# A change to a kernel

A Trainium2 kernel in Tile. Each change is traced through the code before it is run; then its result is given, and at the end why.

## The inputs

From the reference program:

~~~python
D_MODEL = 1024
BATCH = 1
SEQ = 512
DEPTH = 1
N_META = 16
HEAD_DIM = 64
SWA_Q_HEADS = D_MODEL // (2 * HEAD_DIM)
SWA_KV_HEADS = max(SWA_Q_HEADS // 4, 1)
SWA_GROUP = SWA_Q_HEADS // SWA_KV_HEADS
FOX_HEADS = D_MODEL // (2 * HEAD_DIM)
SWA_Q_W = SWA_Q_HEADS * HEAD_DIM
SWA_KV_W = SWA_KV_HEADS * HEAD_DIM
FOX_W = FOX_HEADS * HEAD_DIM
D_MIX = SWA_Q_W + FOX_W
OFF_QA = SWA_Q_W
OFF_KA = OFF_QA + SWA_KV_W
OFF_VA = OFF_KA + SWA_KV_W
OFF_QB = OFF_VA + FOX_W
OFF_KB = OFF_QB + FOX_W
OFF_VB = OFF_KB + FOX_W
D_PROJ = OFF_VB + FOX_HEADS
WINDOW = 128
BLOCK = 128
N_BUCKETS = 32
MAX_DISTANCE = 128
D_FF = -(-8 * D_MODEL // (3 * 256)) * 256
EPS = 1e-6
NEG_INF = -1e30
CHUNK = 64
A_HEADS = 8
A_DK = 128
A_DV = 128
A_QK = A_HEADS * A_DK
A_V = A_HEADS * A_DV
CONV_W = 4
CONV_CH = 2 * A_QK + A_V
B_HEADS = 8
B_DK = 128
B_DV = 128
B_K = B_HEADS * B_DK
B_V = B_HEADS * B_DV
IN_SPLITS = (A_QK, A_QK, A_V, A_HEADS, A_HEADS, A_V, B_K, B_V, B_K, B_V, D_MODEL, D_MODEL)
def setup_inputs(seed=0):
    out = dict(first_inputs(seed))
    for name, value in second_inputs(seed + 1).items():
        if name != "x":
            out[name + "_2"] = value
    return out
def setup_inputs(seed=0):
    import zlib
    import numpy as np
    out = dict(_drawn_inputs(seed))
    spreads = {}
    factors = {'sinks': 8.0,
     'norm1_2': 4.811,
     'a_onorm_2': 19.729,
     'b_lower_bound_2': 31.036,
     'b_onorm_2': 64.0,
     'norm2_2': 30.224,
     'final_norm_2': 8.08}
    for name, (base, spread) in spreads.items():
        noise = np.random.default_rng([zlib.crc32(name.encode()), seed]).standard_normal(out[name].shape)
        drawn = base * np.exp(spread * noise) if base else spread * noise
        out[name] = jnp.asarray(drawn.astype(out[name].dtype))
    for name, factor in factors.items():
        out[name] = (out[name] * factor).astype(out[name].dtype)
    return out
~~~

## The kernel

This version passes the check below. Parts that the changes do not touch are left out, as marked.

~~~python
from contextlib import ExitStack
import numpy as np
import concourse.bass as bass
import concourse.tile as tile
from concourse import mybir
from concourse._compat import with_exitstack
F32 = mybir.dt.float32
F32R = mybir.dt.float32r
BF16 = mybir.dt.bfloat16
I32 = mybir.dt.int32
U32 = mybir.dt.uint32
U8 = mybir.dt.uint8
AF = mybir.ActivationFunctionType
OP = mybir.AluOpType
AX = mybir.AxisListType
PSUM = bass.MemoryType.PSUM
P = 128
T = 512
NB = 4
D = 1024
KC = 8
NM = 16
TE = T + NM
# ... lines 24 to 49 left out
PROJ1 = [("qa", 0), ("qa", 1), ("qb", 0), ("kb", 0), ("qb", 1), ("kb", 1), ("qa", 2), ("qa", 3), ("qb", 2), ("kb", 2), ("qb", 3), ("kb", 3)]
# ... lines 51 to 138 left out
def act(n, table=None):
    return ("A", 190 + n * 0.833, table) if table else ("A", 190 + n * 0.833)
def vec(n):
    return ("D", 70 + n / 0.96)
def pool(n):
    return ("G", 120 + 2 * n)
pool_ = pool
def mm32(n, k=1):
    return ("P", k * 1.68 * max(n, 128))
def mm32h(m, k=1):
    return ("P", k * 1.68 * m)
def mmr(n, k=3):
    return ("P", k * 0.425 * n)
# ... lines 152 to 158 left out
class Stream:
    def __init__(self, b):
        self.b, self.items, self.raw, self.out = b, [], {}, {}
    def add(self, key, src, w, eng="D"):
        self.items.append((key, src, w, eng))
    def loads(self):
        b = self.b
        for key, src, w, _ in self.items:
            yield "acq", "raw"
            self.raw[key] = b.t(b.wp, [P, 1024], F32, tag="raw", bufs=RAW)[:, :w]
            b.nc.sync.dma_start(self.raw[key], src)
            yield "spawn", g_dma(P * w * 4, ("raw", key))
    def splits(self):
        b = self.b
        for key, src, w, eng in self.items:
# ... lines 174 to 178 left out
            b.nc.scalar.copy(hi, raw)
            yield vec(w) if eng == "D" else pool(w)
            (b.nc.vector if eng == "D" else b.nc.gpsimd).tensor_sub(lo, raw, hi.bitcast(F32))
# ... lines 182 to 186 left out
class Builder:
    def __init__(self, ctx, tc, ins, outs, dump=None):
# ... lines 189 to 194 left out
        self.ps = ctx.enter_context(tc.tile_pool(name="ps", bufs=8, space=PSUM, reuse_waits="tile"))
# ... lines 196 to 199 left out
        self.d.tokens(raw=RAW, w=WBUF, pj=2, m=6, hg=0)
# ... lines 201 to 211 left out
    def pool(self, stack, name, bufs=1, side=None):
        return stack.enter_context(self.tc.tile_pool(name=name, bufs=bufs, side=side, reuse_waits="tile"))
# ... lines 214 to 219 left out
    def bank(self):
        return self.t(self.ps, [P, 512], F32, tag="bk")
# ... lines 222 to 237 left out
    def weights(self, upto):
        i, add = self.i, self.W.add
        if upto in (1, 99):
            for ci in range(2):
                for k0, n in V1:
                    add(("v", ci, k0), i["w_in_v"][ci][:, 320 * k0:320 * (k0 + n)], 320 * n, "G" if ci == 0 else "D")
            add("f", i["w_in_f"], 64)
            add("ka", i["w_in_s"][4], D)
            for nm, j in PROJ1:
                add((nm, j), i["w_in_s"][j + {"qa": 0, "qb": 5, "kb": 9}[nm]], D)
# ... lines 248 to 276 left out
    def split(self, raw, hi, lo):
        self.nc.scalar.copy(hi, raw)
# ... lines 279 to 289 left out
    def g_mm(self, hT, w, ps):
        nc = self.nc
        for kc in range(0, KC, 2):
            yield mmr(sum(c for _, _, c in ps), 6)
            for k in (kc, kc + 1):
                a = [t_[:, k * P:(k + 1) * P] for t_ in w]
                for p, o, c in ps:
# ... lines 297 to 323 left out
    def rsqrt(self, out, ss, n, part=None):
        nc, np_ = self.nc, ss.shape[0]
        v = self.t(self.sm, [P, 2], F32, tag="rsq")[:np_]
        ev = self.uid("rsq")
        def g_half():
            yield vec(1)
            if part is None:
                nc.vector.tensor_scalar(v[:, 0:1], ss, -0.5 / n, -0.5 * EPS, OP.mult, OP.add)
            else:
                nc.vector.scalar_tensor_tensor(v[:, 0:1], ss, -0.5 / n, part[:, 1:2], OP.mult, OP.add)
# ... lines 334 to 336 left out
        nc.scalar.activation(out, ss, AF.Ln, scale=1.0 / n, bias=self.eps[:np_] if part is None else part[:, 0:1])
        yield act(1, "le")
        nc.scalar.activation(out, out, AF.Exp, scale=-0.5)
        yield "wait", ev
        yield vec(250)
        nc.vector.scalar_tensor_tensor(v[:, 1:2], out, v[:, 0:1], out, OP.mult, OP.mult)
        nc.vector.scalar_tensor_tensor(out, v[:, 1:2], 1.5, out, OP.add, OP.mult)
    def rs_part(self, part, ss, n):
        yield vec(100)
        self.nc.vector.tensor_scalar(part[:, 0:1], ss, 1.0 / n, EPS, OP.mult, OP.add)
        self.nc.vector.tensor_scalar(part[:, 1:2], ss, -0.5 / n, -0.5 * EPS, OP.mult, OP.add)
    def g_part(self, eng, fn, n, ev):
        yield {"A": act, "D": vec, "G": pool}[eng](n)
        fn({"A": self.nc.scalar, "D": self.nc.vector, "G": self.nc.gpsimd}[eng])
        yield "set", ev
    def g_norm(self, pool_, xb, grow, hT, c0, ev, bufs, np_=P, keep=None, eng="D", free=None, part=None):
# ... lines 353 to 363 left out
            yield "spawn", self.g_part("G", lambda e: e.tensor_mul(y[:, 512:], xb[:, 512:], g2), 512, (ev, "xg"))
# ... lines 365 to 370 left out
        if eng == "G":
            yield "wait", (ev, "xg")
            second = lambda e: e.activation(y[:, 512:], y[:, 512:], AF.Copy, scale=ss[:, 1:2])
        else:
            second = lambda e: e.scalar_tensor_tensor(y[:, 512:], xb[:, 512:], ss[:, 1:2], g2, OP.mult, OP.mult)
        yield "spawn", self.g_part("A" if eng == "G" else "D", second, 512, (ev, "y")), 1
        yield vec(512)
        nc.vector.scalar_tensor_tensor(y[:, :512], xb[:, :512], ss[:, 1:2], grow[:np_, :512], OP.mult, OP.mult)
        for half in range(2):
# ... lines 380 to 383 left out
            yield "acq", "pj"
# ... lines 385 to 390 left out
            nc.scalar.copy(h, p)
            yield vec(4 * np_)
            nc.vector.tensor_sub(l, p, h.bitcast(F32))
            yield "rel", "pj"
        yield "set", ev
    def row(self, pool, name, n=D):
        src = self.i[name]
        tl = pool.tile([P, n], F32, name="row_" + name, tag="row_" + name)
        self.nc.sync.dma_start(tl, bass.AP(tensor=src.tensor, offset=src.offset, ap=[[0, P], [1, n]]))
        return tl
    def g_out_proj(self, name, act, c0, n, outs, free=None):
        def mm(p, c, b, wt, u):
            self.mm3(p, act(c, b), [t_[:, u * 512:(u + 1) * 512] for t_ in wt], c == c0, c == c0 + n - 1)
        for half in range(2):
            ps, held = [None] * NB, []
            for c, k in chunk_pairs(c0, n):
                wt = yield from self.W.get((name, half, c))
                if half and c >= c0 + n - 2 * HELD:
                    held.append((c, k, wt))
                    continue
                for u in range(k):
                    yield "wait", (name, c + u)
                    for b in range(NB):
                        if ps[b] is None:
                            yield "acq", "m"
                            ps[b] = self.bank()
                        yield mmr(512)
                        mm(ps[b], c + u, b, wt, u)
                yield "rel", "w"
            for b in range(NB):
                for c, k, wt in held:
                    yield mmr(512, 3 * k)
                    for u in range(k):
                        mm(ps[b], c + u, b, wt, u)
                    if b == NB - 1:
                        yield "rel", "w"
                yield "spawn", outs[half](b, ps[b]), 2 + BP * b
        yield "set", (name, "done")
    def residual(self, pool, post, src, pre, hT, ev, part=None):
# ... lines 430 to 434 left out
        def half_in(b, p, half):
            c = slice(half * 512, (half + 1) * 512)
# ... lines 437 to 456 left out
        def half0(b, p):
            yield ("A", 0, "le")
# ... lines 459 to 462 left out
        def fetch(b):
            xo[b] = self.t(pool, [P, D], F32, tag="pres", bufs=2)
            yield "dma", 4 * P * D
            nc.sync.dma_start(xo[b], src(b))
            yield "set", (ev, "src", b)
        def done(b, p):
# ... lines 469 to 471 left out
            yield "wait", (ev, "src", b)
# ... lines 473 to 476 left out
            def add(e, c):
                e.scalar_tensor_tensor(o[:, c], y[:, b, c], ss[:, b, 4:5], o[:, c], OP.mult, OP.add)
                nc.sync.dma_start(self.xd[:, b, c], o[:, c])
            yield "spawn", self.g_part("D", lambda e: add(e, slice(512, D)), 512, ((ev, b), "o"))
            yield vec(512)
            add(nc.vector, slice(0, 512))
# ... lines 483 to 485 left out
            if b < 2:
                if b:
                    yield "wait", (ev, "src", 2)
                yield from fetch(b + 2)
        return half0, done
    def g_evac(self, eng, fn, n, tag, ev=None):
        yield act(n) if eng == "A" else vec(n)
        fn()
        if tag:
            yield "rel", tag
        if ev:
            yield "set", ev
    def log1pexp_neg_abs(self, pool_, z, np_, n, tag):
        nc = self.nc
        tl = lambda s: self.t(pool_, [np_, n], F32, tag=tag + s, bufs=1)
        e, u, c, l = tl("e"), tl("u"), tl("c"), tl("l")
        yield vec(n)
        nc.vector.scalar_tensor_tensor(e, z, -1.0, z, OP.mult, OP.max)
        yield act(n, "le")
        nc.scalar.activation(e, e, AF.Exp, scale=-1.0)
        yield vec(2 * n)
        nc.vector.tensor_scalar(u, e, 1.0, None, OP.add)
        nc.vector.scalar_tensor_tensor(c, u, -1.0, e, OP.add, OP.subtract)
# ... lines 509 to 515 left out
    def block1(self, s2):
# ... lines 517 to 520 left out
        with ExitStack() as s1:
# ... lines 522 to 534 left out
            def part(c, p):
                yield act(T)
                nc.scalar.copy(mh[0][:, c, :], p)
# ... lines 538 to 543 left out
            d.add(self.move("m", "pj", 2), 0)
# ... lines 545 to 552 left out
        with ExitStack() as s1:
# ... lines 554 to 557 left out
            keep = lambda half: lambda b, p: self.g_evac("A", lambda: nc.scalar.copy(part[:, b, half * 512:(half + 1) * 512], p), 512, "m")
# ... lines 559 to 568 left out
    def g_ffn(self, hT, ff):
        nc, i = self.nc, self.i
        at = {}
        def g_ff(j):
# ... lines 573 to 585 left out
            nc.scalar.copy(hi, sg)
# ... lines 587 to 604 left out
                yield "rel", "ff"
    def attention(self, mix, xin):
        nc, tc, i, d = self.nc, self.tc, self.i, self.d
        with ExitStack() as sa:
            d.tokens(xb=XB)
            pa = self.pool(sa, "b1a")
            tl = lambda shape, name, dt=F32: pa.tile(shape, dt, name=name, tag=name)
            fz = tl([8, TE], "fz")
            hT = self.normed(TE)
            with ExitStack() as sx:
                px = self.pool(sx, "b1x")
                rows = []
                def grow():
                    if not rows:
                        rows.append(self.row(px, "ln_pre_mix"))
                    return rows[0]
# ... lines 621 to 628 stand in the diff
                vm = tl([64, 3, 256], "vm")
                cmask = tl([P, P], "cmask", BF16)
                nc.gpsimd.memset(cmask, 0.0)
                nc.gpsimd.affine_select(out=cmask, in_=cmask, compare_op=OP.is_ge, fill=NEG, base=0, pattern=[[-1, P]], channel_multiplier=1)
                def fill():
                    yield "wait", ("n1", 3)
                    for t_, v_ in ((vm, 0.0), (qb[64:66], 1.0), (kb[64:66], 1.0)):
                        yield pool(1700)
                        nc.gpsimd.memset(t_, v_)
                    yield "set", "filled"
                d.add(fill(), 6)
                d.add(self.W.splits(), 6)
                d.add(self.W.loads(), 7)
                d.add(self.g_proj1(hT, fz, qa, ka, qb, kb, v, vm), 5)
                for b in range(NB + 1):
                    d.run(until=("n1", b))
            with ExitStack() as s:
                d.add(self.g_forget(self.pool(s, "b1f"), fz, qb, kb), 2)
                self.aw = pw = self.pool(s, "swa")
                sink = pw.tile([P, 2, 2, 2], F32, name="sink", tag="sink")
                src = i["sinks_p"]
                nc.sync.dma_start(sink.rearrange("p a b c -> p (a b c)"), bass.AP(tensor=src.tensor, offset=src.offset, ap=[[0, P], [1, 8]]))
                d.tokens(att=ATT, bias=5, ssc=4, fsc=3, two=1, pT=4)
                d.add(self.g_swa(sink.rearrange("p a b c -> p a (b c)"), qa, ka, v, vm, mix), 3)
                d.add(self.g_fox(cmask, qb, kb, v, vm, mix), 4)
# ... lines 654 to 657 left out
    def g_load_norm(self, pool_, src, grow, hT, c0, np_, ev, keep=None, put=None):
# ... lines 659 to 661 left out
        self.nc.sync.dma_start(xb, src)
# ... lines 663 to 667 left out
        yield from self.g_norm(pool_, xb, g, hT, c0, ev, 2, np_, keep, free="xb")
    def g_proj1(self, hT, fz, qa, ka, qb, kb, v, vm):
        nc, i, W = self.nc, self.i, self.W
        HS = ((0, NM + 2 * P), (NM + 2 * P, 2 * P))
        blk = lambda b: (P, NM + b * P) if b < NB else (NM, 0)
        def part(w, k0, n, b, ps, ci):
            np_, c0 = blk(b)
            yield "wait", ("n1", b)
            if ps[b] is None:
                yield "acq", "m"
                ps[b] = self.bank()
            yield mmr(320, 3 * n)
            for u in range(n):
                kc = k0 + u
                self.mm3(ps[b][:np_, :320], [t_[:, kc, c0:c0 + np_] for t_ in hT],
                         [t_[:, u * 320:(u + 1) * 320] for t_ in w], kc == 0, kc == KC - 1)
        for ci in range(2):
            ps, ws = [None] * (NB + 1), {}
            if ci == 0:
                for b in range(NB - 1):
                    for k0, n in V1:
                        if k0 not in ws:
                            ws[k0] = yield from W.get(("v", ci, k0))
                        yield from part(ws[k0], k0, n, b, ps, ci)
            for k0, n in V1:
                w = ws.get(k0) or (yield from W.get(("v", ci, k0)))
                for b in range(NB + 1) if ci else (NB - 1, NB):
                    yield from part(w, k0, n, b, ps, ci)
                yield "rel", "w"
            for b in range(NB + 1):
                np_ = P if b < NB else NM
                yield "spawn", self.g_evac("D", lambda b=b, ci=ci, np_=np_, p=ps[b]: nc.vector.tensor_copy(
# ... lines 700 to 704 left out
        for u, (o, c) in enumerate(HS):
            yield "acq", "pj"
            p = self.bank()[:8, :c]
            yield mmr(c, 24)
            for kc in range(KC):
                self.mm3(p, [t_[:, kc * 8:(kc + 1) * 8] for t_ in w], [h[:, kc, o:o + c] for h in hT], kc == 0, kc == KC - 1)
            yield "spawn", self.g_evac("A", lambda p=p, o=o, c=c: nc.scalar.activation(fz[:, o:o + c], p, AF.Identity, bias=bf), c, "pj",
                                       ("fz", u)), 2
        yield "rel", "w"
        def halves(k):
            w = yield from W.get(k)
            yield "acq", "pj"
            yield "acq", "pj"
            ps = [self.bank() for _ in HS]
            yield from self.g_mm(hT, w, [(p[:, :c], o, c) for p, (o, c) in zip(ps, HS)])
            yield "rel", "w"
            return ps
        for k in ["ka"] + [(nm, j) for nm, j in PROJ1]:
# ... lines 723 to 739 stand in the diff
                ps = yield from halves(k)
                for u, (o, c) in enumerate(HS):
                    def evk(p=ps[u], j=j, o=o, c=c):
                        for hf in range(2):
                            nc.vector.tensor_copy(kb[0:64, 2 * j + hf, o:o + c], p[64 * hf:64 * hf + 64, :c])
                    yield "spawn", self.g_evac("D", evk, 2 * c, "pj", ("kb", j, u)), 2
                continue
            w = yield from W.get(k)
            yield "acq", "pj"
            p = self.bank()
# ... lines 750 to 762 stand in the diff
        yield "wait", "filled"
        yield "dma", 10000
        for g in range(3):
            for hh in range(4):
                c = 64 * (hh % 2) if g == 0 else P + 256 * (g - 1) + 64 * hh
                self.nc.sync.dma_start(vm[NM * hh:NM * (hh + 1), g, 64 * hh:64 * hh + 64], v[:NM, NB, c:c + 64])
        yield "set", "vm"
    def g_forget(self, pg, fz, qb, kb):
        nc = self.nc
        for u in range(2):
            yield "wait", ("fz", u)
        l, (e, cum, ncum) = yield from self.log1pexp_neg_abs(pg, fz, 8, TE, "ls")
        yield vec(5 * TE)
        nc.vector.scalar_tensor_tensor(fz, fz, 0.0, l, OP.min, OP.subtract)
        nc.vector.tensor_tensor_scan(cum, self.one[:8, :].to_broadcast([8, TE]), fz, 0.0, OP.mult, OP.add)
        nc.vector.tensor_scalar(ncum, cum, -1.0, None, OP.mult)
# ... lines 779 to 781 left out
        nc.sync.dma_start(qb[64:65, :, :], cum[:, NM:])
        nc.sync.dma_start(kb[65:66, :, :], ncum)
        yield "set", ("cum",)
    def g_heads(self, ev, g, b, heads, v, vm, mix, sink=None):
# ... lines 786 to 789 left out
        pm = self.t(pw, [P, 4, NM], F32, tag="pm", bufs=ATT + 1)
        begun = []
        yield "fork", [f(st, pm, (po[:, 64 * hh:64 * hh + 64], begun)) for hh, f in enumerate(heads)]
# ... lines 793 to 798 left out
        nc.scalar.copy(mT, p)
        yield "rel", "m"
        yield vec(300)
        if sink is not None:
            nc.vector.tensor_add(st[:, 3], sink, st[:, 0])
            yield act(4, "le")
            nc.scalar.activation(st[:, 2], st[:, 3], AF.Exp)
            yield vec(100)
        if sink is not None or b == NB - 1:
            nc.vector.tensor_add(st[:, 1], st[:, 1], st[:, 2])
        nc.vector.reciprocal(st[:, 4], st[:, 1])
        yield "wait", "vm"
        yield mm32(256)
        nc.tensor.matmul(po, mT, vm, start=False, stop=True)
        yield vec(256)
        nc.vector.tensor_tensor(mix.rearrange("p (h c) -> p h c", c=64), po.rearrange("p (h c) -> p h c", c=64),
                                st[:, 4, :, None].to_broadcast([P, 4, 64]), OP.mult)
        yield "rel", "m"
        yield "rel", "att"
# ... lines 818 to 825 stand in the diff
            bt = []
            for hh in range(4):
                yield "wait", ("qa", 2 * g + hh // 2)
                yield "acq", "bias"
                t_ = self.t(self.aw, [P, 416], F32, tag="bias", bufs=5)
                bt.append(t_)
                yield "dma", P * 416 * 4
                nc.sync.dma_start(t_, i["swa_bias"][4 * (hh % 2) + 2 * g + hh // 2])
            for b in range(NB):
                yield "acq", "att"
                heads = [lambda st, pm, po, hh=hh, b=b, g=g: self.g_swa1(bt[hh], b, g, hh, qa, ka, v, sink, st, pm, po) for hh in range(4)]
                yield "spawn", self.g_heads("swa", g, b, heads, v, vm[:, 0], mix[:, b, 256 * g:256 * g + 256], sink[:, g])
            for hh in range(4):
                for b in range(NB):
                    yield "wait", ("swb", g, hh, b)
                yield "rel", "bias"
    def g_swa1(self, bt, b, g, hh, qa, ka, v, sink, st, pm, po):
        nc, pw = self.nc, self.aw
        k0 = 64 * (hh % 2)
        w = 2 * P if b else P
# ... lines 846 to 853 stand in the diff
        nc.vector.tensor_add(sc[:, :n], ps[:, :n], bt[:, :272] if b else bt[:, 272:416])
        nc.vector.reduce_max(st[:, 0, hh:hh + 1], sc[:, :n], axis=AX.X)
        nc.vector.tensor_scalar(st[:, 0, hh:hh + 1], st[:, 0, hh:hh + 1], sink[:, g, hh:hh + 1], -1.0, OP.max, OP.mult)
        yield "rel", "m"
        yield "set", ("swb", g, hh, b)
        yield act(n, "le")
        nc.scalar.activation(sc[:, :n], sc[:, :n], AF.Exp, bias=st[:, 0, hh:hh + 1], accum_out=st[:, 1, hh:hh + 1])
        yield from self.g_pv(sc, NM, w // P, "ssc", v, b + 1 - w // P, slice(k0, k0 + 64), pm[:, hh], po, "A")
    def g_pv(self, sc, c0, nb, tok, v, b0, vc, pm, po, eng):
        nc = self.nc
        yield pool(NM)
        nc.gpsimd.tensor_copy(pm, sc[:, :NM])
        yield "acq", "m"
        p = self.bank()
        yield mmt(nb)
        for j in range(nb):
# ... lines 870 to 873 left out
        if eng == "A":
            yield act(nb * P)
            nc.scalar.copy(pT, p[:, :nb * P])
# ... lines 877 to 885 left out
    def g_fox(self, cmask, qb, kb, v, vm, mix):
# ... lines 887 to 889 left out
        for g in range(2):
            for j in (2 * g, 2 * g + 1):
                yield "wait", ("qb", j)
                for u in range(2):
                    yield "wait", ("kb", j, u)
            for b in range(NB):
                yield "acq", "att"
                heads = [lambda st, pm, po, hh=hh, b=b, g=g: self.g_fox1(cmask, b, 4 * g + hh, hh, qb, kb, v, st, pm, po) for hh in range(4)]
                yield "spawn", self.g_heads("fox", g, b, heads, v, vm[:, 1 + g], mix[:, b, 512 + 256 * g:768 + 256 * g])
    def g_fox1(self, cmask, b, h, hh, qb, kb, v, st, pm, po):
        nc, pw = self.nc, self.aw
        n = NM + P * (b + 1)
        q = qb[:, h, b * P:(b + 1) * P]
# ... lines 903 to 908 left out
        parts = [(banks[0], 0, n - P), (banks[1], n - P, P)] if two else [(banks[0], 0, n)]
        yield mm32(n, 1 + two * 0.1)
        for u, (p, o, c) in enumerate(parts):
            own = u == len(parts) - 1
# ... lines 913 to 916 left out
        for u, (p, o, c) in enumerate(parts):
            nc.vector.reduce_max(st[:, u * 3, hh:hh + 1], p[:, :c], axis=AX.X, negate=True)
        if two:
            nc.vector.tensor_tensor(st[:, 0, hh:hh + 1], st[:, 0, hh:hh + 1], st[:, 3, hh:hh + 1], OP.min)
# ... lines 921 to 923 left out
        for u, (p, o, c) in enumerate(parts):
            nc.scalar.activation(sc[:, o:o + c], p[:, :c], AF.Exp, bias=st[:, 0, hh:hh + 1], accum_out=st[:, 1 + u, hh:hh + 1])
# ... lines 926 to 929 left out
        yield from self.g_pv(sc, NM, b + 1, "fsc", v, 0, slice(P + 64 * h, P + 64 * h + 64), pm[:, hh], po, "AD"[h % 2])
    def block2_setup(self, s):
        nc, i = self.nc, self.i
        k = self.b2 = self.pool(s, "b2")
        tl = lambda shape, name, dt=F32: k.tile(shape, dt, name=name, tag=name)
# ... lines 935 to 955 left out
        idb = self.ident[:64, None, :].to_broadcast([64, NB, P])
# ... lines 957 to 965 left out
    def g_gates(self, hT):
        nc, i, k = self.nc, self.i, self.b2
        tl = lambda shape, name, dt=F32: k.tile(shape, dt, name=name, tag=name)
# ... lines 969 to 983 left out
        nc.vector.tensor_scalar(self.lb1, self.lb, -1.0, 1.0, OP.mult, OP.add)
        nc.vector.tensor_scalar(al, al, -1.0, None, OP.mult)
# ... lines 986 to 990 left out
        nc.vector.tensor_add(z, p[:, :, 8:16], dtb[:, None, :].to_broadcast([P, NB, 8]))
# ... lines 992 to 998 left out
        nc.vector.tensor_mul(la, z, al[:, None, :].to_broadcast([P, NB, 8]))
# ... lines 1000 to 1004 left out
        yield mm32(P, 3)
# ... lines 1006 to 1019 left out
        yield mm32(P, 4)
# ... lines 1021 to 1027 left out
    def block2_begin(self):
        self.front, self.gate = {}, {}
        self.d.tokens(nr=1, hnr=1, gt=2, **{"f" + nm: self.bufs(nm) for nm in self.NAMES})
        self.d.add(self.g_proj2(self.hT), 8)
    NAMES = ("q", "k", "v", "ga", "f", "bq", "gb", "vT")
    def bufs(self, nm):
        return 1 if nm == "vT" else 3 if nm in FR3 else 2
    def g_proj2(self, hT):
# ... lines 1036 to 1039 left out
        yield from self.g_tiles(hT, keys[:3], "pj", "n3", out)
# ... lines 1041 to 1043 left out
        yield mmr(T, 24)
# ... lines 1045 to 1048 left out
        yield from self.g_tiles(hT, keys[3:], "pj", "n3", out, 0)
        keys = [("gate", j, u) for j in range(KC) for u in range(2)]
        names = iter(self.NAMES[:7] * 2 + ("vT", "sig"))
        for k in keys:
            nm = next(names)
            yield "acq", "gt" if nm == "sig" else "f" + nm
            w = yield from self.W.get(k)
            yield "acq", "pj"
# ... lines 1057 to 1059 left out
            yield "spawn", self.g_gate(k, nm, p), 2
        yield "set", "proj2"
    def g_ba(self, p):
# ... lines 1063 to 1065 left out
        nc.scalar.copy(s, p[:16, :])
# ... lines 1067 to 1072 left out
    def g_gate(self, k, nm, p):
        g = self.gate[k[1:]] = self.t(self.pf, [P, T], F32, tag="fr" + nm if nm != "sig" else nm, bufs=2 if nm == "sig" else self.bufs(nm))
        yield act(T, "sig")
        self.nc.scalar.activation(g, p, AF.Sigmoid)
        yield "rel", "pj"
        yield "set", k
    def g_front(self, h, j, p, tag):
        nc = self.nc
        nm = self.NAMES[j]
        yield "wait", "heads"
        yield "acq", "f" + nm
        fr = self.front.setdefault(h, {})
        c = fr[nm] = self.t(self.pf, [P, T], F32, tag="fr" + nm, bufs=self.bufs(nm))
        if j < 3:
            cw = self.cw[:, 8 * j + h, :]
            yield act(T)
            nc.scalar.activation(c, p, AF.Copy, scale=cw[:, 3:4])
            for s in range(1, 4):
                yield vec(T)
                nc.vector.scalar_tensor_tensor(c[:, s:], p[:, :T - s], cw[:, 3 - s:4 - s], c[:, s:], OP.mult, OP.add)
        else:
            yield act(T)
            nc.scalar.copy(c, p)
        yield "rel", tag
        yield "set", (h, nm) if nm == "vT" else (h, nm, "raw")
        if nm == "gb":
            for nm2 in self.NAMES[:7]:
                yield "wait", (h, nm2, "raw")
            for nm2 in ("k", "q", "f", "bq", "v", "ga", "gb"):
                c2 = fr[nm2]
                if nm2 in ("f", "gb"):
                    yield act(T, "sig")
                    nc.scalar.activation(c2, c2, AF.Sigmoid)
                    yield "set", (h, nm2)
                else:
# ... lines 1108 to 1110 left out
                    nc.scalar.activation(sg, c2, AF.Sigmoid)
                    yield "spawn", self.g_mul(c2, sg, (h, nm2)), 3
# ... lines 1113 to 1117 left out
    def g_finish(self, pool_, o, gain, gate, tag, done, ev, qs):
# ... lines 1119 to 1126 left out
        nc.scalar.copy(hi, sq)
# ... lines 1128 to 1131 left out
        yield mmr(T, 2)
# ... lines 1133 to 1135 left out
        nc.scalar.activation(sq, p, AF.Ln, bias=self.eps2, scale=1.0 / P)
        yield "rel", "m"
        yield act(T, "le")
        nc.scalar.activation(sq, sq, AF.Exp, scale=-0.5)
        yield vec(T)
        nc.vector.scalar_tensor_tensor(sq, o, gain, sq, OP.mult, OP.mult)
# ... lines 1142 to 1146 left out
        for t_ in done:
            yield "rel", t_
        yield "set", ev
    def g_finish_tok(self, pool_, o, gain, gate, done, ev):
# ... lines 1151 to 1156 left out
        nc.scalar.activation(st[:, 1], st[:, 0], AF.Ln, bias=self.eps, scale=1.0 / P)
        yield act(4, "le")
        nc.scalar.activation(st[:, 1], st[:, 1], AF.Exp, scale=-0.5)
        yield vec(T)
        nc.vector.tensor_tensor(on, o, st[:, 1, :, None].to_broadcast([P, NB, P]), OP.mult)
# ... lines 1162 to 1170 left out
        nc.vector.scalar_tensor_tensor(out, p, gain, gate, OP.mult, OP.mult)
        yield "rel", "hg"
        for t_ in done:
# ... lines 1174 to 1179 left out
    def take_second(self, t_, p, lv, m):
        s = 1 << lv
        sh = [m, NB, 64 // s, s]
        mk = self.second(self.lvT[:m, lv, :], s)[:, None].to_broadcast(sh)
# ... lines 1184 to 1193 left out
    def g_decay(self, pool_, h):
        nc, R = self.nc, self.gd[h]
        tl = lambda tag, shape=(P, T), dt=F32, **kw: self.t(pool_, list(shape), dt, tag=tag, **kw)
        blk = lambda t_, b: t_[:, b * P:(b + 1) * P]
        lg = [tl("lg" + u, dt=F32R) for u in "hl"]
        for t_, l in zip(lg, self.las):
            yield pool(2 * T)
            nc.gpsimd.tensor_mul(t_.rearrange("p (b c) -> p b c", b=NB), self.m_gt[:, None, :].to_broadcast([P, NB, P]),
                                 l.bitcast(F32)[:, :, h, None].to_broadcast([P, NB, P]))
        yield "acq", "m"
        p = self.bank()
        yield mmr(T, 1)
        nc.tensor.matmul(p, self.sel[:, h:h + 1].to_broadcast([64, P]), self.hl, start=True, stop=True)
# ... lines 1207 to 1210 left out
        if h:
            for nm in ("cn", "aq"):
                yield "wait", (h - 1, nm)
        yield "acq", "m"
        p = self.bank()
        yield mmr(T)
# ... lines 1217 to 1230 left out
        nc.scalar.copy(du, p)
        yield "rel", "m"
        yield "set", (h, "decay")
    def g_keys(self, pool_, h):
        nc, R = self.nc, self.gd[h]
        tl = lambda tag, shape=(P, T), dt=F32, **kw: self.t(pool_, list(shape), dt, tag=tag, **kw)
# ... lines 1237 to 1253 left out
        nc.scalar.activation(st[:, 2], st[:, 1], AF.Exp, scale=-0.5)
        yield vec(250)
        nc.vector.tensor_mul(st[:, 4], self.beta[:, :, h], st[:, 2])
        nc.vector.scalar_tensor_tensor(st[:, 5], st[:, 4], -1.0, st[:, 2], OP.mult, OP.mult)
        nc.vector.tensor_mul(st[:, 3], self.dbt[:, :, h], st[:, 5])
        yield "set", (h, "st")
        for b in range(NB):
            yield act(P)
            nc.scalar.activation(blk(kdc, b), blk(p, b), AF.Copy, scale=self.kd[:, b, h:h + 1])
        yield "rel", "m"
        yield "set", (h, "keys")
    def g_gdn1(self, pool_, h):
        nc = self.nc
        tl = lambda tag, shape=(P, T), dt=F32, **kw: self.t(pool_, list(shape), dt, tag=tag, **kw)
        blk = lambda t_, b: t_[:, b * P:(b + 1) * P]
        v4 = lambda t_: t_.rearrange("p (b c) -> p b c", b=NB)
        for nm in ("decay", "st", "q", "v"):
            yield "wait", (h, nm)
# ... lines 1272 to 1276 left out
        def g_cn():
            yield "acq", "m"
            p = self.bank()
            yield mm32(P, 4)
# ... lines 1281 to 1283 left out
            for b in range(NB):
                yield vec(P)
                nc.vector.scalar_tensor_tensor(blk(cn, b), blk(p, b), R["st"][:, 5, b:b + 1], blk(R["dl"], b), OP.mult, OP.mult)
# ... lines 1287 to 1289 left out
        def g_qk():
            yield "acq", "m"
            p = self.bank()
            yield mm32(P, 4)
# ... lines 1294 to 1303 left out
            nc.scalar.activation(q, q, AF.Square, scale=float(P * EPS ** 0.5))
        def g_tok():
# ... lines 1306 to 1312 left out
            for b in range(NB):
                yield act(P)
                nc.scalar.activation(blk(vb, b), blk(p, b), AF.Copy, scale=R["st"][:, 4, b:b + 1])
            yield "rel", "m"
        def g_inverse():
# ... lines 1318 to 1320 left out
            nc.gpsimd.tensor_copy(v4(invT), self.ident[:, None, :].to_broadcast([P, NB, P]))
# ... lines 1322 to 1329 left out
            nc.vector.copy_predicated(v4(invT), self.lvT[:, 0, None, :].to_broadcast([P, NB, P]), v4(p))
            yield "rel", "m"
            for lv in range(1, 7):
# ... lines 1333 to 1348 left out
                nc.scalar.copy(v4(inv)[:m, :, :w], v4(pi)[:m, :, :w])
# ... lines 1350 to 1361 left out
                nc.scalar.copy(xt[:m], px[:m, :256])
# ... lines 1363 to 1385 left out
        for b in range(NB):
# ... lines 1387 to 1389 left out
            if S is not None:
                yield mm32(P)
# ... lines 1392 to 1396 left out
                nc.vector.scalar_tensor_tensor(r2, p[:, :P], R["st"][:, 3, b:b + 1], r, OP.mult, OP.add)
                r = r2
                yield mm32(P)
                nc.tensor.matmul(blk(po, b), S, blk(R["db"], b), start=True, stop=False)
            yield mm32(P)
# ... lines 1402 to 1404 left out
            nc.scalar.copy(vn, p[:, P:2 * P])
            if b < NB - 1:
                pS = p[:, 256:384]
                yield mm32(P)
                nc.tensor.matmul(pS, blk(R["kdc"], b), vn, start=True, stop=True)
            yield mm32(P)
            nc.tensor.matmul(blk(po, b), vn, blk(R["aq"], b), start=S is None, stop=True)
            if b < NB - 1:
# ... lines 1413 to 1416 left out
                else:
                    nc.vector.scalar_tensor_tensor(S2, S, self.gl[:, b, h:h + 1], pS, OP.mult, OP.add)
# ... lines 1419 to 1423 left out
    def g_hgrn(self, pool_):
        yield "wait", "gates"
        for h in range(8):
            for nm in ("f", "bq", "vT"):
                yield "wait", (h, nm)
            yield from self.g_hgrn1(pool_, h)
    def g_hgrn1(self, pool_, h):
        nc = self.nc
        tl = lambda tag, shape=(P, T), dt=F32, **kw: self.t(pool_, list(shape), dt, tag=tag, **kw)
# ... lines 1433 to 1437 left out
        pv = self.bank()
        yield mmt(4)
        for b in range(NB):
            nc.tensor.transpose(blk(pv, b), blk(fr["vT"], b), self.ident)
# ... lines 1442 to 1444 left out
        nc.scalar.copy(vtok, pv)
        yield "rel", "hg"
        yield vec(T)
        nc.vector.tensor_scalar(f, f, self.lb1[:, h:h + 1], self.lb[:, h:h + 1], OP.mult, OP.add)
        k, q = tl("k"), tl("q")
        yield vec(T)
        nc.vector.tensor_scalar(k, f, -1.0, 1.0, OP.mult, OP.add)
# ... lines 1452 to 1457 left out
        def g_take(pa, lv, m):
            if lv < 0:
                yield vec(T)
                nc.vector.copy_predicated(v4(aT), self.lvT[:, 7, None, :].to_broadcast([P, NB, P]), v4(pa))
# ... lines 1462 to 1466 left out
        for lv in range(-1, 7):
# ... lines 1468 to 1471 left out
            yield mm32h(m, 4) if lv >= 0 else mm32(P, 4)
# ... lines 1473 to 1478 left out
            if lv < 0:
                yield "rel", "fbq"
                continue
# ... lines 1482 to 1486 left out
            nc.vector.tensor_mul(qv[:, :, 1, :], qv[:, :, 1, :], Fv[:, :, 0:1].to_broadcast(sh))
            nc.vector.tensor_mul(kv[:, :, 0, :], kv[:, :, 0, :], Fv[:, :, 1:2].to_broadcast(sh))
# ... lines 1489 to 1500 left out
        nc.scalar.copy(kt, p[:, :3 * P])
# ... lines 1502 to 1504 left out
        yield mm32(P, 3)
# ... lines 1506 to 1510 left out
        for b in range(1, NB - 1):
            nc.vector.scalar_tensor_tensor(blk(S, b), blk(S, b - 1), F[:, b:b + 1], blk(p, b), OP.mult, OP.add)
# ... lines 1513 to 1517 left out
        yield mm32(P, 2 * NB - 1)
# ... lines 1519 to 1525 left out
    def block2(self):
        nc, tc, i, d = self.nc, self.tc, self.i, self.d
        with ExitStack() as s1:
# ... lines 1529 to 1541 left out
            def g_split():
                for n, (o, (_, u, h)) in enumerate(self.outs):
# ... lines 1544 to 1547 left out
                    nc.scalar.copy(hi, o)
# ... lines 1549 to 1565 left out
    def wo2_outs(self):
        nc, r = self.nc, {}
        def half0(b, p):
            yield ("A", 0, "le")
# ... lines 1570 to 1599 left out
    def g_branch(self, oh, ol, m2):
        for j in range(KC):
            for u in range(2):
# ... lines 1603 to 1605 left out
                for kc in range(KC):
                    yield "wait", ("os", u, kc)
                    yield mmr(T)
# ... lines 1609 to 1611 left out
    def g_mix(self, j, u, p, m2):
# ... lines 1613 to 1625 left out
        nc.scalar.copy(m2[0][:, j, :], g)
# ... lines 1627 to 1700 left out
    def g_peer_pe(self, hT):
# ... lines 1702 to 1705 left out
        yield from self.g_tiles(hT, [("pq", j) for j in range(3)], "pj", "n4", out)
        self.acc, n, held = None, 0, []
        for k in order[3:]:
# ... lines 1709 to 1712 left out
            if k[0] == "pq":
                yield "acq", "pj"
# ... lines 1715 to 1717 left out
                yield "spawn", out(k, p, "pj"), 2
            elif k[0] == "u":
                if U0 <= k[1] < LEAD:
                    yield "wait", ("batch", min(int((k[1] - U0) * UB), (NB - 1) * (P // 4) - 1))
                yield "acq", "pj"
# ... lines 1723 to 1726 left out
            else:
# ... lines 1728 to 1737 left out
                if P - 3 <= j < P - 1:
                    continue
                for b in range(NB - 1):
                    c = slice(b * P, (b + 1) * P)
                    for half in range(2):
                        for j, w, wh, wl in held:
                            yield mmr(512, 3)
                            for a_, v_, first, last in ((wh, w[0], True, False), (wh, w[1], False, False), (wl, w[0], False, True)):
                                nc.tensor.matmul(self.acc[b][half], a_[:, c], v_[:, half * 512:(half + 1) * 512],
# ... lines 1747 to 1754 left out
    def g_gelu(self, j, p):
# ... lines 1756 to 1760 left out
        yield "rel", "pj"
        yield "set", ("u", j)
    def g_scores(self, n, p, tag):
# ... lines 1764 to 1768 left out
        nc.scalar.copy(qt, p)
# ... lines 1770 to 1772 left out
        yield mm32(P, 4)
# ... lines 1774 to 1779 left out
        nc.scalar.copy(sc.rearrange("p b c -> p (b c)"), p)
# ... lines 1781 to 1804 left out
    def g_route(self, h, bs, ei):
        nc = self.nc
        tl = lambda tag, shape, dt=F32, bufs=2: self.t(self.rt, list(shape), dt, tag=tag, bufs=bufs)
# ... lines 1808 to 1815 left out
        nc.vector.tensor_scalar(tf[:, 0], tf[:, 0], float(P), None, OP.mult)
        cs, ci = tl("cs", [P, NB, 50]), tl("ci", [P, NB, 50])
        for c, parts in ((cs, PAIRS), (ci, PAIRS8)):
            t_ = ts if c is cs else tf
            yield vec(70 * len(parts) + 200)
            o = 0
            for a, na, b, n in parts:
                sh = [P, NB, na, n]
                nc.vector.tensor_add(c[:, :, o:o + na * n].rearrange("p b (a u) -> p b a u", u=n),
                                     t_[:, 1, :, None, b:b + n].to_broadcast(sh), t_[:, 0, :, a:a + na, None].to_broadcast(sh))
# ... lines 1826 to 1834 left out
        for n, (b, nb, r, np_) in enumerate(((0, 4, 0, 20), (0, 2, 8, 50), (2, 2, 8, 50))):
# ... lines 1836 to 1840 left out
            nc.vector.tensor_tensor(oh, self.pair[:, None, None, :np_].to_broadcast(sh), pf[:, b:b + nb, r:r + 8, None].to_broadcast(sh), OP.is_equal)
            yield "spawn", self.g_times(oh, ci[:, b:b + nb, None, :np_].to_broadcast(sh), (h, n))
# ... lines 1843 to 1851 left out
        oh, dst, ev, n = o
# ... lines 1853 to 1855 left out
    def g_peer_gates(self, pool_, bs, ei, ex, idx):
# ... lines 1857 to 1862 left out
        nc.vector.tensor_tensor(bs, bs, den[:, :, :, None].to_broadcast(sh), OP.subtract)
# ... lines 1864 to 1874 left out
        nc.vector.tensor_mul(bs, bs, den[:, :, :, None].to_broadcast(sh))
        yield "set", "gate"
    def g_dense_gates(self, pool_, gate, idx, gd):
        nc = self.nc
        tl = lambda tag, shape, dt=F32, bufs=2: self.t(pool_, list(shape), dt, tag=tag, bufs=bufs)
# ... lines 1880 to 1883 left out
        for b in range(1, NB):
# ... lines 1885 to 1898 left out
            for g in range(P // TB):
# ... lines 1900 to 1902 left out
                c = slice(g * TB, (g + 1) * TB)
                hi, lo = tl("hi", [P, TB, 16]), tl("lo", [P, TB, 8])
                yield vec(2 * 16 * TB + 8 * TB + 140)
                for t_, r in ((hi, 3), (lo, 4)):
                    sh = list(t_.shape)
                    nc.vector.tensor_tensor(t_, io[:, None, :sh[2]].to_broadcast(sh), tr[:, r, c, None].to_broadcast(sh), OP.is_equal)
                nc.vector.tensor_mul(hi, hi, tr[:, 2, c, None].to_broadcast([P, TB, 16]))
# ... lines 1910 to 1919 left out
    def g_three(self, oa, hi, lo, t0, ev, end):
        c, sh = slice(t0 + 1, t0 + 4), [P, 3, 16, 8]
        yield pool(3 * P)
        self.nc.gpsimd.tensor_mul(oa[:, 1:, :].rearrange("p t (a c) -> p t a c", c=8),
                                  hi[:, c, :, None].to_broadcast(sh), lo[:, c, None, :].to_broadcast(sh))
# ... lines 1925 to 1927 left out
    def g_hot(self, oa, ob, io, c, tr, gs, t0, ev, dst, last):
        nc = self.nc
        yield vec(180 + 60 + 4 * P)
        nc.vector.tensor_scalar(oa[:, 0, :], io, tr[:, 0, c:c + 1], tr[:, 2, c:c + 1], OP.is_equal, OP.mult)
# ... lines 1932 to 2045 left out
            yield "spawn", self.g_part("G", lambda e, xb=xb, half=half: e.tensor_mul(xb, xb, g[:, half * 512:(half + 1) * 512]), 512, ("out", b, half))
# ... lines 2047 to 2059 left out
    def fake(self, grow, ev, hT, keep=None):
# ... lines 2061 to 2112 left out
def layout(a):
# ... lines 2114 to 2116 left out
    qa = w[:, :512].reshape(D, 8, 64)[:, heads].reshape(D, 512)
# ... lines 2118 to 2180 left out
~~~

## The check

Each version is built for the chip and then run in the instruction-level simulator with its race detector on. The run must end, and the outputs must be finite and agree with the reference within bounds. A version can fail by a data race, a semaphore race, a deadlock, NaN or inf, wrong values, a read of memory that it has not written, or a refusal by the build. The simulator fills memory that was never written with NaN and refuses most reads of bytes that still belong to an earlier tile. Tile gives a tile its slot at its first write; tiles of one tag take their slots in the order in which the code first writes them, while other ready work may be reordered; a deadlock over slots is found when the kernel is built. The race detector takes semaphore waits and drains, with what follows from them, as order. Queue order serves between TensorE's matmuls and transposes, except in the row-tile case below; on another engine it does not order a compute instruction's write after an earlier compute instruction's read, whatever the distance. It also counts as data races, when nothing orders them, two engines on one PSUM bank and 32-partition quadrant, reads included; two matmuls from different row tiles of one tiling mode into one bank and quadrant; and two Pool instructions in which different Q7 cores both read or both write the same 16 partitions, the cores being counted from each operand's start partition. A wait on an engine's compute instruction covers its earlier compute instructions. Most reads of SBUF or PSUM bytes last written under another tensor's name are refused, padding included.

## Change 1, to the kernel above

~~~diff
--- before.py
+++ after.py
@@ -621,8 +621,8 @@
                 for b in range(NB + 1):
                     d.add(self.g_load_norm(px, xin[:, b, :] if b < NB else i["meta_tokens"], grow, hT, NM + b * P if b < NB else 0,
                                            P if b < NB else NM, ("n1", b)), 1)
-                qa = tl([P, 4, T], "qa")
-                ka = tl([P, NB, 2 * P + NM], "ka")
+                qa = tl([P, 8, T], "qa", F32R)
+                ka = (tl([P, 2, NB, 2 * P + NM], "kah", F32R), tl([64, 2, NB, 2 * P + NM], "kal", F32R))
                 qb = tl([66, 8, T], "qb")
                 kb = tl([66, 8, TE], "kb")
                 v = tl([P, NB + 1, 640], "v")
@@ -723,17 +723,36 @@
             if k == "ka":
                 ps = yield from halves(k)
                 c2 = lambda p, o: p[:, o:o + 2 * P].rearrange("p (b c) -> p b c", c=P)
-                def evka(u, p=ps):
+                def evka(e, u, v, p=ps):
+                    kh, kl = ka[0][0:64, v], ka[1][:, v]
+                    pv = [t_[64 * v:64 * v + 64] for t_ in p]
                     if u == 0:
-                        nc.vector.tensor_copy(ka[:, :, :NM], p[0][:, None, :NM].to_broadcast([P, NB, NM]))
-                        nc.scalar.copy(ka[:, 0, NM:NM + P], p[0][:, NM:NM + P])
-                        nc.vector.tensor_copy(ka[:, 1:3, NM:NM + P], c2(p[0], NM))
-                        nc.scalar.copy(ka[:, 1, NM + P:], p[0][:, NM + P:NM + 2 * P])
+                        parts = [((slice(None), slice(0, NM)), pv[0][:, None, :NM].to_broadcast([64, NB, NM])),
+                                 ((0, slice(NM, NM + P)), pv[0][:, NM:NM + P]),
+                                 ((slice(1, 3), slice(NM, NM + P)), c2(pv[0], NM)),
+                                 ((1, slice(NM + P, NM + 2 * P)), pv[0][:, NM + P:NM + 2 * P])]
                     else:
-                        nc.vector.tensor_copy(ka[:, 3, NM:NM + P], p[1][:, :P])
-                        nc.scalar.copy(ka[:, 2:4, NM + P:], c2(p[1], 0))
-                for u in range(2):
-                    yield "spawn", self.g_evac("A", lambda u=u: evka(u), 500, "pj", ("ka", u)), 2
+                        parts = [((3, slice(NM, NM + P)), pv[1][:, :P]),
+                                 ((slice(2, 4), slice(NM + P, NM + 2 * P)), c2(pv[1], 0))]
+                    for (b, c), src in parts:
+                        if e == "A":
+                            nc.scalar.copy(kh[:, b, c], src)
+                        else:
+                            nc.vector.tensor_sub(kl[:, b, c], src, kh[:, b, c].bitcast(F32))
+                def g_ka():
+                    for u in range(2):
+                        for v_ in range(2):
+                            yield act(900 - 400 * u)
+                            evka("A", u, v_)
+                            yield vec(900 - 400 * u)
+                            evka("D", u, v_)
+                        yield "rel", "pj"
+                    for v_ in range(2):
+                        yield pool(1088)
+                        for b, c in ((slice(0, 1), slice(0, NM + P)), (slice(1, NB), slice(0, NM + 2 * P))):
+                            nc.gpsimd.tensor_copy(ka[0][64:128, v_, b, c], ka[0][0:64, v_, b, c].bitcast(F32))
+                    yield "set", "ka"
+                yield "spawn", g_ka(), 2
                 continue
             nm, j = k
             if nm == "kb":
@@ -750,13 +769,22 @@
             yield from self.g_mm(hT, w, [(p, NM, T)])
             yield "rel", "w"
             if nm == "qa":
-                ev = lambda p=p, j=j: nc.scalar.activation(qa[:, j, :], p, AF.Copy, scale=0.125)
-            else:
-                def ev(p=p, j=j):
-                    for hf in range(2):
-                        nc.scalar.activation(qb[0:64, 2 * j + hf, :], p[64 * hf:64 * hf + 64, :], AF.Copy, scale=0.125)
-            yield "spawn", self.g_evac("A", ev, T if nm == "qa" else 2 * T, "pj", k), 2
+                yield "spawn", self.g_qa(qa, j, p), 2
+                continue
+            def ev(p=p, j=j):
+                for hf in range(2):
+                    nc.scalar.activation(qb[0:64, 2 * j + hf, :], p[64 * hf:64 * hf + 64, :], AF.Copy, scale=0.125)
+            yield "spawn", self.g_evac("A", ev, 2 * T, "pj", k), 2
         yield from self.move("pj", "m", 2)
+    def g_qa(self, qa, j, p):
+        for hf in range(2):
+            q, src = qa[:, 2 * j + hf, :], p[64 * hf:64 * hf + 64, :]
+            yield act(T)
+            self.nc.scalar.activation(q[0:64], src, AF.Copy, scale=0.125)
+            yield vec(T)
+            self.nc.vector.scalar_tensor_tensor(q[64:128], src, 0.125, q[0:64].bitcast(F32), OP.mult, OP.subtract)
+        yield "rel", "pj"
+        yield "set", ("qa", j)
     def g_vm(self, v, vm):
         for b in range(2):
             yield "wait", ("v", b, NB)
@@ -818,8 +846,7 @@
         yield "set", (ev, g, b)
     def g_swa(self, sink, qa, ka, v, vm, mix):
         nc, i = self.nc, self.i
-        for u in range(2):
-            yield "wait", ("ka", u)
+        yield "wait", "ka"
         for b in range(NB + 1):
             yield "wait", ("v", 0, b)
         for g in range(2):
@@ -846,8 +873,10 @@
         n = w + NM
         yield "acq", "m"
         ps = self.bank()
-        yield mm32(n)
-        nc.tensor.matmul(ps[:, :n], qa[k0:k0 + 64, 2 * g + hh // 2, b * P:(b + 1) * P], ka[k0:k0 + 64, b, :n], start=True, stop=True)
+        yield mmr(n, 2)
+        q = qa[:, 4 * g + hh, b * P:(b + 1) * P]
+        nc.tensor.matmul(ps[:, :n], q, ka[0][:, hh % 2, b, :n], start=True, stop=False)
+        nc.tensor.matmul(ps[:, :n], q[0:64], ka[1][:, hh % 2, b, :n], start=False, stop=True)
         yield "acq", "ssc"
         sc = self.t(pw, [P, 272], F32, tag="sc", bufs=4)
         yield vec(2 * n + 200)
~~~

### Trace

1. Hunks in order.
Hunk 1: `qa` grows from [128,4,512] F32 to [128,8,512] F32R. `ka` becomes a pair: `kah` [128,2,4,272] and `kal` [64,2,4,272], both F32R, in pool `b1a`.
Hunk 2: the `ka` evacuation is rewritten. ACT writes the high part on partitions 0-63, VectorE writes the residue to `kal`, and Pool copies the high part to partitions 64-127. One event `"ka"` replaces `("ka", u)`.
Hunk 3: `g_qa` evacuates each q bank into eight per-head slices, high part on rows 0-63 and residue on rows 64-127.
Hunk 4: `g_swa` waits for `"ka"`.
Hunk 5: one K=64 fp32 matmul becomes a K=128 and a K=64 F32R matmul into one bank.

2. Space. `qa` goes from 8192 to 16384 bytes per partition. `ka` goes from 4352 to 8704+8704=17408, since a 64-partition tile still takes its bytes on all partitions. The growth is 21248 bytes. The values of RAW, WBUF, XB, the `hT` tile and the pools' nesting are in left-out lines, so no total can be formed. This remains an open risk, with nothing printed that shows an overflow.

3. Are all bytes of `kah` that are read also written? For u=0, `HS[0]` is (0, 272). The parts write columns 0:16 of all four blocks, 16:144 of block 0 from bank columns 16:144, 16:144 of blocks 1 and 2 from columns 16:272 in two pieces, and 144:272 of block 1 from 144:272. For u=1, `HS[1]` is (272, 256). Block 3 gets 16:144 from columns 0:128, and blocks 2 and 3 get 144:272 from columns 0:256. So b=0 holds 144 columns, and b=1, 2, 3 hold 272 each: meta, previous block, own block. Block 0's columns 144:272 stay unwritten. The Pool copy takes `(slice(0, 1), slice(0, NM + P))` for block 0, avoiding them. The matmul reads `:n` with n=144 at b=0 and 272 otherwise. `kal` receives the same parts. No unwritten byte is read.

4. Shapes. `kh = ka[0][0:64, v]` is [64,4,272]. With `(slice(None), slice(0, NM))` it is [64,4,16], against a broadcast [64,4,16]. With `(0, slice(16, 144))` both sides are [64,128]. With `slice(1, 3)` both are [64,2,128], `c2` giving (b c) from 256 columns. `kh` and `kl` match each other. All agree.

5. Late closures: `g_ka` runs after the loop has moved on to other keys. `evka` fixes `p=ps` as a default. `c2` and `evka` are bound only in the `"ka"` branch, and the later `evk` defines its own names. The `v` parameter hides the v tile inside `evka` only. In `g_qa` the bank is an argument. Nothing is rebound under it.

6. Operand legality. `tensor_sub(kl, src, kh.bitcast(F32))` has src in PSUM at partition 0 or 64, and one SBUF input at 0. `scalar_tensor_tensor(q[64:128], src, 0.125, q[0:64].bitcast(F32), ...)` likewise has one PSUM and one SBUF tensor. The Trainium skill's VectorE page makes the hang need two SBUF tensor inputs in different quadrants, and its refusal compares SBUF inputs; each of these has just one. Its PSUM page allows one PSUM tensor input per Vector instruction, which holds. Starts are 0 and 64. Pool reads and writes SBUF only. ACT's broadcast read of [64,4,16] is a step of zero in the free dimension, an ordinary element step.

7. Orders and banks in the k evacuation. For u=0, v=0, ACT reads bank rows 0-63 and writes `kh`; VectorE reads the same rows and `kh`. VectorE needs `kh`, so at least each part is a true dependency. Could ACT's third part meet VectorE's first part on the bank? The builder tracks same-bank pairs of two engines within a tensor and serializes them, so the emission order (all ACT parts, then all VectorE parts) stands. At v=1, ACT takes rows 64-127. The same tracker orders it. In `g_qa` the pattern is the same with one instruction each.

8. Pool copies: for v=0 and v=1, two instructions each, reading rows 0-63 and writing rows 64-127. Do different Q7 cores touch the same bytes? Counted from the operand start, cores 0-3 serve reads 0-63 and writes 64-127 in all four. The four destinations are disjoint in v or block. The `fill` memsets write other tiles. When the bytes are later reused, PE's reads of `kah` lie between, and the tile's release depends on all accessors, so a Pool write by other cores comes after PE, which comes after these copies. That closes it for shared bytes; other Pool instructions in which different cores write the same 16 partitions of other tiles, such as the `"G"` weight splits, are not traced here.

9. Tokens. `halves("ka")` acquires "pj" twice; `g_ka` does `yield "rel", "pj"` at the end of each u, twice. A qa bank acquires one and `g_qa` releases one. `g_ka` and `g_qa` acquire nothing, so they cannot block each other. `yield "rel"` for u comes after both engines' reads of bank u are emitted. The later `move("pj", "m", 2)` gets its two tokens back.

10. Events. `g_swa` does `yield "wait", "ka"`, set once after the Pool copies. `("qa", j)` is set for j=0..3, and the waits are for `2 * g + hh // 2`, 0..3. The printed lines hold no other waiter on `("ka", u)`; `g_fox`'s first lines are left out. Whether `W.get` uses the plain name `"ka"` as an event is also in left-out lines; `("qa", j)` already served both as weight key and as event, and those lines give no sign of a clash.

11. Head mapping. Formerly the q rows were `64 * (hh % 2)` of j=2g+hh//2; `g_qa` puts them at 2j+hf = 4g+hh. For g=1, hh=3: j=3, hf=1, slice 7, which is read as `4 * g + hh`=7. K uses rows 64(hh%2) as v=hh%2, read as `hh % 2`. Correct for first, middle and last.

12. Arithmetic. The K=128 matmul sums qh·kh over rows 0-63 and ql·kh over rows 64-127, since `kah` repeats the high part. The K=64 one adds qh·kl. Missing is only ql·kl, a product of two rounding residues. The residue is `0.125*src - qh`, with qh read back after rounding. This is the same three products that a three-pass F32R product takes, so the values should hold.

13. The two matmuls share a bank: `start=True, stop=False`, then `start=False, stop=True` on the same 128x n output. The first clears and sets the bits on all those columns; the second adds. Could it count as different row tiles? Rows 0-127 and rows 0-63 are not two row tiles of one tiling mode, and they are issued in order; the PSUM rule names different row tiles of one mode. VectorE's reads wait on the pair through the tile dependency. The old row-64 tile has gone.

14. Weighing. No fault was found in ordering, coverage, mapping or tokens. The residual risk is the unsummed 21248 bytes, a build refusal. The riskiest new access is the PE read of `kah` rows 64-127, closed by the Pool loop with `(slice(1, NB), slice(0, NM + 2 * P))` ahead of `yield "set", "ka"`. The forecast is that this version will pass.

Verdict before the run: it passes the check (chance of passing: 80 in 100).

### Result

The version passed the check.

## Why change 1 passed

A near version read memory that it had not written, or went out of bounds:

~~~text
RuntimeError: Attempt to read data for sbuf tensor kah_101 (id: 15) accessed memory that's partially uninitialized
~~~

From that version to this one:

~~~diff
--- before.py
+++ after.py
@@ -750,5 +750,6 @@
                     for v_ in range(2):
                         yield pool(1088)
-                        nc.gpsimd.tensor_copy(ka[0][64:128, v_], ka[0][0:64, v_].bitcast(F32))
+                        for b, c in ((slice(0, 1), slice(0, NM + P)), (slice(1, NB), slice(0, NM + 2 * P))):
+                            nc.gpsimd.tensor_copy(ka[0][64:128, v_, b, c], ka[0][0:64, v_, b, c].bitcast(F32))
                     yield "set", "ka"
                 yield "spawn", g_ka(), 2
~~~

The place most easily broken is block 0 of `kah`. For each `v`, the tile has four blocks of 2 * 128 + 16 = 272 columns, but block 0 has no previous block.

In `evka`, `slice(0, NM)` fills columns 0:16 of all four blocks, and `(0, slice(NM, NM + P))` fills block 0's 16:144. The `NM + P` onward parts go to blocks 1, 2 and 3 only. Block 0's columns 144:272 are therefore never written on rows 0-63.

The new Pool copy to rows 64-127 is another reader of rows 0-63. Its first range, `(slice(0, 1), slice(0, NM + P))`, stops at column 144; its second takes all 272 columns of blocks 1 to 3. The matmul stops at the same place: `w = 2 * P if b else P` and `n = w + NM` give 144 at b=0 and 272 otherwise.

The near version copied `ka[0][0:64, v_]` whole, taking block 0's 128 unwritten columns for each `v_`. Its message names `kah_101` as "partially uninitialized". The message does not name the instruction, but the two versions differ only in that copy, so the copy is the reader. The rule comes from the check: a Pool copy's read of memory not written is refused, even where nobody uses the result.

On a chip. No chip run of this version is shown, and a pass in the simulator leaves that open.

The trace in hindsight. The forecast was right. Step 3 decided it: it listed each written range, found "Block 0's columns 144:272 stay unwritten", and saw that the Pool copy avoids them. That is exactly what the near version's run confirms.

One wording is false, without effect on the forecast: step 1 has `g_qa` evacuate each q bank into eight slices, but each bank fills two of the eight, `2 * j + hf`, as step 11 counts them. Recounted: the growth is 8192 + 13056 = 21248 bytes, and the written ranges are 144 columns for block 0 and 272 for the others.

The pass settles that the tiles whose total step 2 could not form do fit, and that the event name which step 10 left to unseen lines breaks nothing. Step 12 names no code for its three-pass comparison, and the body of `mm3` is not printed; the pass shows only that the values stay within the check's bounds.

To carry over. When a change adds a copy of a tile whose blocks are filled unevenly, list the written columns per block and check that the copy's range stays inside them, even where later readers skip the gap.
